# A change to a kernel

A Trainium2 kernel in raw Bass. Each change is traced through the code before it is run; then its result is given, and at the end why.

## The inputs

From the reference program:

~~~python
D_MODEL = 1024
BATCH = 1
SEQ = 512
DEPTH = 1
PLE_DIM = 256
ATTN_HEADS = 8
ATTN_KV_HEADS = 2
ATTN_HEAD_DIM = 64
ATTN_GROUPS = ATTN_HEADS // ATTN_KV_HEADS
WINDOW = 128
ATTN_BLOCK = 128
ROPE_THETA = 10000.0
DN_HEADS = 4
DN_HEAD_DIM = 128
DN_CONV = 4
DN_CHUNK = 64
D_FF = 4 * D_MODEL
EPS = 1e-6
ATTN_Q = ATTN_HEADS * ATTN_HEAD_DIM
ATTN_KV = ATTN_KV_HEADS * ATTN_HEAD_DIM
DN_W = DN_HEADS * DN_HEAD_DIM
MIX_WIDTH = ATTN_Q + DN_W
SPLIT_SIZES = (ATTN_Q, ATTN_KV, ATTN_KV, DN_W, DN_W, DN_W, DN_W, DN_HEADS, DN_HEADS)
D_IN = sum(SPLIT_SIZES)
CONV_CH = 3 * DN_W
RET_HEADS = 4
RET_DK = 128
RET_DV = 256
RET_CHUNK = 128
DIFF_HEADS = 4
DIFF_DK = 128
DIFF_DV = 256
Q_BLOCK = 128
N_GROUPS = 4
EXPERTS_PER_GROUP = 8
N_EXPERTS = 32
TOP_K = 2
D_EXPERT = 512
MOE_BLOCK = 128
RET_QK = 512
RET_V = 1024
DIFF_QK = 1024
DIFF_V = 1024
IN_OFFSETS = (512, 1024, 2048, 3072, 4096, 5120, 6144, 7168)
D_IN_2 = 8192
_drawn_inputs = setup_inputs
def setup_inputs(seed=0):
    out = dict(first_inputs(seed))
    for name, value in second_inputs(seed + 1).items():
        if name != "x":
            out[name + "_2"] = value
    return out
def setup_inputs(seed=0):
    import zlib
    import numpy as np
    out = dict(_drawn_inputs(seed))
    spreads = {}
    factors = {'sinks': 4.029,
     'norm_ple': 12.241,
     'lam_k2_2': 2.759,
     'diff_norm_2': 3.633,
     'b_router_expert_2': 3.697,
     'norm_final_2': 8.466,
     'b_router_group_2': 3.398}
    for name, (base, spread) in spreads.items():
        noise = np.random.default_rng([zlib.crc32(name.encode()), seed]).standard_normal(out[name].shape)
        drawn = base * np.exp(spread * noise) if base else spread * noise
        out[name] = __import__('jax').numpy.asarray(drawn.astype(out[name].dtype))
    for name, factor in factors.items():
        out[name] = (out[name] * factor).astype(out[name].dtype)
    return out
~~~

## The kernel

This version passes the check below. Parts that the changes do not touch are left out, as marked.

~~~python
from contextlib import ExitStack
import numpy as np
import concourse.bass as bass
from concourse import mybir
F32 = mybir.dt.float32
F32R = mybir.dt.float32r
I32 = mybir.dt.int32
ALU = mybir.AluOpType
ACT = mybir.ActivationFunctionType
AX = mybir.AxisListType.X
P = 128
D = 1024
T = 512
KT = D // P
# ... lines 15 to 23 left out
NG, EPG, NE, DE = 4, 8, 32, 512
# ... lines 25 to 29 left out
CHUNK = 2048
# ... lines 31 to 83 left out
        self.sem, self.names = sem, names
    def at(self, name, unit=0):
        return self.sem, unit * len(self.names) + self.names.index(name) + 1
def build(nc, IN, out):
    ctx = ExitStack()
    with ctx:
        names = {}
        def sem(name):
            return ctx.enter_context(nc.semaphore(name))
# ... lines 93 to 103 left out
        def place(name, at, shape, dtype=F32):
            n = int(np.prod(shape[1:]))
            assert at + n <= slab_floats, (name, at + n)
            names[name] = nc.alloc_sbuf_tensor_at(name, shape, dtype, offset=base + 4 * at)
            return names[name]
        o_raw = 0
        o_whi = o_raw + RAW * CHUNK
        o_wlo = o_whi + PAIR * CHUNK
        o_h = o_wlo + PAIR * CHUNK
# ... lines 113 to 117 left out
        raw = place("raw", o_raw, [P, RAW, CHUNK])
        whi = place("whi", o_whi, [P, PAIR, CHUNK], F32R)
        wlo = place("wlo", o_wlo, [P, PAIR, CHUNK], F32R)
# ... lines 121 to 150 left out
        def unit(w, c0, cols=T, rows=(4, 4), done=None, on=None):
            u, at, mine = len(unit_chunks), 0, []
            if done is None:
                where = on if on is not None else 1 - unit_side[-1] if unit_side else 0
                unit_nth.append(unit_side.count(where))
                unit_side.append(where)
            for i, r in enumerate(rows):
                src = w[at * P:(at + r) * P, c0:c0 + cols].rearrange("(k p) n -> p k n", p=P)
                at += r
                mine.append(len(chunks))
                chunks.append((src, r, cols))
                if i < len(rows) - 1:
# ... lines 163 to 168 left out
        def load_chunk(sp, n):
            if n >= RAW:
                sp.wait_ge(split_done, n - RAW + 1)
            src, r, cols = chunks[n]
            dst = raw[:, n % RAW, 0:r * cols].rearrange("p (k n) -> p k n", n=cols)
            sp.dma_start(dst, src).then_inc(raw_full[n % RAW], 16)
        def split_chunk(pool, n):
            _, rows, cols = chunks[n]
            w, r, s = rows * cols, n % RAW, n % PAIR
# ... lines 178 to 184 left out
        def chunk_high(act, n):
            _, rows, cols = chunks[n]
            w, r, s = rows * cols, n % RAW, n % PAIR
# ... lines 188 to 191 left out
        def chunk_low(dve, n):
            _, rows, cols = chunks[n]
            w, r, s = rows * cols, n % RAW, n % PAIR
# ... lines 195 to 205 left out
        def linear(pe, u, a, feature_major=True, ready=None, between=None, inside=(), only=None, free=None):
# ... lines 207 to 210 left out
            for i, n in enumerate(mine):
                _, rows, cols = chunks[n]
                if only is not None and i != only:
                    k0 += rows
                    continue
                pe.wait_ge(split_done, n + 1)
                wh = whi[:, n % PAIR, 0:rows * cols].rearrange("p (k n) -> p k n", n=cols)
                wl = wlo[:, n % PAIR, 0:rows * cols].rearrange("p (k n) -> p k n", n=cols)
                for m in range(4):
                    c = slice(m * P, m * P + P)
                    if k0 == 0 and nth(u) >= 1:
                        pe.wait_ge(lin_free[side(u)], 4 * nth(u) - 3 + m)
                    if k0 == 0 and free is not None and m in free:
                        pe.wait_ge(*free[m])
                    for k in range(rows):
                        kk = k0 + k
                        if ready is not None and m == 0 and ready[1] + kk >= 0:
# ... lines 228 to 241 left out
                if k0 == 0 and between is not None:
                    between()
                k0 += rows
        def linear_tile(pe, u, a, m):
            hi, lo = a
            n, = unit_chunks[u]
            c = slice(m * P, m * P + P)
# ... lines 249 to 252 left out
            wh = whi[:, n % PAIR, 0:CHUNK].rearrange("p (k n) -> p k n", n=T)
            wl = wlo[:, n % PAIR, 0:CHUNK].rearrange("p (k n) -> p k n", n=T)
# ... lines 255 to 257 left out
        w_in = IN["w_in"][0]
# ... lines 259 to 261 left out
        U_kv = unit(w_in, W_AK, cols=2 * P, done=(kv_full, 7))
# ... lines 263 to 267 left out
        w_o = IN["w_o"][0]
        U_wa = [unit(w_o[0:T, :], c, rows=(4,), on=0) for c in (0, T)]
        U_wo = [unit(w_o[T:D, :], c, rows=(4,)) for c in (0, T)]
        PHASE["wo"] = len(chunks)
        w_up, w_down = IN["w_up"][0], IN["w_down"][0]
        U_mlp = []
        for quarter in range(4):
            ups = [unit(w_up, quarter * D + c) for c in (0, T)]
            downs = [unit(w_down[quarter * D:quarter * D + D, :], c) for c in (0, T)]
# ... lines 277 to 279 left out
        for c in (0, T):
            U_proj.append(unit(IN["w_ple_proj"][0], c, rows=(2,)))
            U_gate.append(unit(IN["w_ple_gate"][0], c))
        ple_end = len(chunks)
        w2 = IN["w_in_2"][0]
# ... lines 285 to 289 left out
        for c in (0, T):
            U_gr.append(unit(w2, W_GR + c))
            U_ro.append(unit(IN["w_ret_o_2"][0], c))
# ... lines 293 to 307 left out
        for part in range(2):
            for i in range(2):
                at = part * 4 * P
                chunks.append((IN["w_diff_o_2"][0][at:at + 4 * P, T * i:T * i + T].rearrange("(k p) n -> p k n", p=P), 4, T))
                if part == 0:
# ... lines 313 to 316 left out
        U_out = [unit(IN["w_out_2"][0], c) for c in (0, T)]
# ... lines 318 to 335 left out
        def squares(act, i, ready, tiles=range(KT), by=None):
            for k in tiles:
# ... lines 338 to 340 left out
                nc.scalar.activation(norm_sq[:, k % 2, :], hT[:, k, :], ACT.Square,
                                     scale=D ** -0.5 if by is None else by[:, k:k + 1]).then_inc(nrm_sq, 1)
# ... lines 343 to 358 left out
        def scale_tiles(dve, gain, shift=None, halfway=None):
            at = 8 * n_split[0]
            n_split[0] += 1
            def low(k):
                dve.wait_ge(nrm_hi, at + k + 1)
                hi = xhi[:, k, :].bitcast(F32)
                if shift is None:
# ... lines 366 to 370 left out
            for k in range(KT):
                if k == 5 and halfway is not None:
# ... lines 373 to 380 left out
        def high_tiles(act, j, shift=None):
            for k in range(KT):
                act.wait_ge(nrm_t, 8 * j + k + 1)
                if shift is None:
# ... lines 385 to 397 left out
        x_tok = place("x_tok", o_yhi, [P, TT, D])
# ... lines 399 to 466 left out
        inv_l, inv_a, inv_t = (quad(n, o_c + 2048 * i) for i, n in enumerate(("inv_l", "inv_a", "inv_t")))
        kbg, v_beta, k_end, a_qk = (quad(n, o_c + 2048 * (3 + i)) for i, n in enumerate(("kbg", "v_beta", "k_end", "a_qk")))
# ... lines 469 to 499 left out
        def residual_tile(dve, u, r, m, norm=None, gain=None):
            dve.wait_ge(lin_full, 4 * u + m + 1)
            if gain is None:
# ... lines 503 to 507 left out
            if norm is not None and r >= 2:
# ... lines 509 to 514 left out
        def blocks_in(eng, which):
            for b in which:
                at = slice(B * b, B * b + B)
                eng.dma_start(low16[at], tri_l[at, :, at].rearrange("j q i -> q j i")).then_inc(l_in, 16)
        def blocks_back(eng, k, dst, done):
            for b in range(NB):
                at = slice(B * b, B * b + B)
# ... lines 522 to 536 left out
        ada_acc = place("ada_acc", o_arena + 5120, [P, 6 * D])
        ada_at = (o_arena + 4096, o_arena + 5120 + 6 * D, o_arena + 5120 + 7 * D)
        ada_w = [place(f"ada_w{i}", ada_at[i], [P, D]) for i in range(3)]
        mlp_relu, mlp_hi, mlp_sq, mlp_ready = (early(n) for n in ("mlp_relu", "mlp_hi", "mlp_sq", "mlp_ready"))
        ADA = 6 * KT
        def ada_load(act, s):
# ... lines 543 to 546 left out
            k, part = s // 6, s % 6
            act.dma_start(ada_w[s % 3][:], IN["w_ada_2"][0][k * P:k * P + P, part * D:part * D + D]).then_inc(ada_in[s % 3], 16)
        def ada_step(dve, s):
            if s >= ADA:
                return
            k, part = s // 6, s % 6
            dve.wait_ge(ada_in[s % 3], 16 * (s // 3 + 1))
            acc, c = ada_acc[:, part * D:part * D + D], vec[:, v_c + k:v_c + k + 1]
# ... lines 555 to 579 left out
        def mod_out(dve, full, c0, n, at, scaled=None):
            dve.wait_ge(mod_full, full)
            nc.vector.tensor_tensor(mod[:, c0:c0 + n], at, vec[:, v_bada + c0:v_bada + c0 + n], ALU.add).then_inc(mod_done, 1)
            if scaled is not None:
# ... lines 584 to 588 left out
        mod_hold = nc.dram_tensor("mod_hold", [P, 3 * D], F32).ap()
# ... lines 590 to 606 left out
        rv = place("rv", o_ret + 4096, [P, TT, D])
# ... lines 608 to 614 left out
        def rotary_dve(dve, u, x, first):
            low, high = slice(0, P // 2), slice(P // 2, P)
            for m in range(4):
                n = first + m
# ... lines 619 to 636 left out
        y_rows = nc.dram_tensor("y_rows", [BLOCKS * P, D], F32).ap()
        y_blank = sem("y_blank")
        def rows_blank(sp, blocks, src=None):
            for i in blocks:
                sp.dma_start(y_rows[i * P:i * P + P, :], (hT if src is None else src)[:, 0:D // T, :].rearrange("p k n -> p (k n)")).then_inc(y_blank, 16)
# ... lines 642 to 644 left out
        with phase() as block:
            @block.sync
            def _(sp):
                sp.dma_start(cbase[:], IN["k_base"][:, 0:4 * P]).then_inc(consts_in, 16)
                for t in range(TT):
                    sp.dma_start(x_tok[:, t, :], IN["x"][0, t * P:t * P + P, :]).then_inc(x_in[t], 16)
                stream_in(sp, PHASE["win"] - 6)
                sp.dma_start(a_log[:], IN["a_log"][0].partition_broadcast(P)).then_inc(ab_in, 16)
                sp.dma_start(dt_bias[:], IN["dt_bias"][0].partition_broadcast(P)).then_inc(ab_in, 16)
                sp.dma_start(c_attn[:], IN["k_attn"]).then_inc(attn_c, 16)
                sp.dma_start(sinks[:], IN["sinks"][0].partition_broadcast(P)).then_inc(sink_in, 16)
                sp.dma_start(c_delta[:, 0:P], IN["k_delta"][:, 0:P]).then_inc(d_c, 16)
                sp.dma_start(c_delta[:, P:], IN["k_delta"][:, (1 + FIRST) * P:]).then_inc(d_c, 16)
# ... lines 658 to 672 left out
                sp.dma_start(mod_hold, ada_acc[:, 3 * D:]).then_inc(mod_kept, 16)
                sp.dma_start(p_tok[:], IN["p"][0, 0].rearrange("(t p) n -> p t n", p=P)).then_inc(p_in, 16)
                stream_in(sp, ple_end)
                sp.wait_ge(ple_mul, KT)
                sp.dma_start(c_rot[:], IN["k_mix2"][:, 0:2 * P]).then_inc(rot_in, 16)
                sp.dma_start(inv_freq[:], IN["k_mix2"][:, 2 * P + RH * T:2 * P + RH * T + 8]).then_inc(rot_in, 16)
                sp.dma_start(pos_i[:], IN["positions_2"][0].partition_broadcast(P)).then_inc(pos_in, 16)
# ... lines 680 to 682 left out
                for h in range(RH):
                    if h >= 2:
                        sp.wait_ge(ret_mask, TT * (h - 1))
                    sp.dma_start(decay[:, h % 2, :], IN["k_mix2"][:, 2 * P + h * T:2 * P + h * T + T]).then_inc(decay_in[h % 2], 16)
# ... lines 687 to 715 left out
            def _(pe):
# ... lines 717 to 736 left out
                for i, u in enumerate(U_dn):
# ... lines 738 to 752 left out
                for half, n in enumerate(kv_chunks):
# ... lines 754 to 763 left out
                    for t in range(TT):
                        c = slice(t * P, t * P + P)
# ... lines 766 to 794 left out
                def scores(i):
# ... lines 796 to 800 left out
                    for j in range(4):
                        h = 4 * g + j
                        r = slice(AHD * (h % 2), AHD * (h % 2) + AHD)
# ... lines 804 to 819 left out
                for i, (n, g) in enumerate(AU):
# ... lines 821 to 839 left out
                def rows(c):
# ... lines 841 to 881 left out
                rows(0)
                turn_out(len(AU) - 1)
                rows(1)
                betas(0)
                betas(1)
                rows(2)
                rows(3)
# ... lines 889 to 996 left out
                for quarter, (ups, downs) in enumerate(U_mlp):
                    for i, u in enumerate(ups):
# ... lines 999 to 1004 left out
                    for i, u in enumerate(downs):
# ... lines 1006 to 1061 left out
            def _(act):
                at = 0
                for name, n in vec_parts:
                    flat = IN[name]
# ... lines 1066 to 1069 left out
                act.dma_start(conv_rows[:], IN["conv_w"][0].rearrange("j (r c) -> (j r) c", c=P)).then_inc(vecs_in, 16)
# ... lines 1071 to 1073 left out
                for t in range(TT):
# ... lines 1075 to 1077 left out
                    nc.scalar.activation(norm_x[:].rearrange("p a n -> p (a n)"), x_tok[:, t, :], ACT.Square, scale=D ** -0.5,
# ... lines 1079 to 1092 left out
                for i, u in enumerate(U_dn):
# ... lines 1094 to 1155 left out
                for c in range(TT):
                    for i, (dst, col) in enumerate(((v_beta, beta[:, c, :]), (k_end, g_col[:, 2, c]))):
# ... lines 1158 to 1165 left out
                for q, (s, c) in enumerate(STEPS):
# ... lines 1167 to 1212 left out
                for i, u in enumerate(mlp_units):
# ... lines 1214 to 1238 left out
                for i in range(2):
# ... lines 1240 to 1245 left out
                    if i == 0:
# ... lines 1247 to 1250 left out
                        nc.scalar.activation(both_col, both_col, ACT.Ln, scale=1.0 / D).then_inc(both_made, 1)
# ... lines 1252 to 1278 left out
                tokens_out(act, U_rv[1], rv[:, :, T:D])
# ... lines 1280 to 1289 left out
            def _(dve):
# ... lines 1291 to 1312 left out
                for i, u in enumerate(U_dn):
                    for n, tap in enumerate((3, 2, 1, 0)):
# ... lines 1315 to 1453 left out
                for i in range(1, B):
                    dve.wait_ge(sub_dve, 2 * i)
                    part = prod16[:, 0:i * i].rearrange("p (j k) -> p j k", k=i)
                    nc.vector.scalar_tensor_tensor(part, inv16[:, 0:i, 0:i], -1.0,
                                                   low16[:, 0:i, i].unsqueeze(1).to_broadcast([P, i, i]), ALU.mult, ALU.mult).then_inc(sub_dve, 1)
                    dve.wait_ge(sub_dve, 2 * i + 1)
                    ins = nc.vector.tensor_reduce(inv16[:, 0:i, i], part, AX, ALU.add)
# ... lines 1461 to 1481 left out
                for q, (s, c) in enumerate(STEPS):
# ... lines 1483 to 1546 left out
                for i, u in enumerate(mlp_units):
# ... lines 1548 to 1626 left out
                for part in TWO_PI:
                    own(nc.vector.scalar_tensor_tensor(r, turns, -float(part), r, ALU.mult, ALU.add))
# ... lines 1629 to 1656 left out
        def mix_act(act, gates, outs):
            for i, u in enumerate(gates):
# ... lines 1659 to 1663 left out
        fq, fk, fv = (place(n, o_ret + 2048 * i, [P, 4, T]) for i, n in enumerate(("fq", "fk", "fv")))
# ... lines 1665 to 1705 left out
        mod_g2 = place("mod_g2", o_yhi, [P, D])
        mod_ffn = place("mod_ffn", o_arena + 10368, [P, 2 * D])
# ... lines 1708 to 1715 left out
        with phase() as block:
            @block.sync
            def _(sp):
# ... lines 1719 to 1726 left out
                sp.dma_start(mod_ffn[:], mod_hold[:, 0:2 * D]).then_inc(mod_in, 16)
                sp.dma_start(w_r[:, :, 0:NG], IN["w_router_group_2"][0].rearrange("(k p) n -> p k n", p=P)).then_inc(router_in, 16)
                sp.dma_start(w_r[:, :, NG:], IN["w_router_expert_2"][0].rearrange("(k p) n -> p k n", p=P)).then_inc(router_in, 16)
                sp.dma_start(b_r[:, 0:NG], IN["b_router_group_2"][0:1, :].partition_broadcast(P)).then_inc(router_in, 16)
                sp.dma_start(b_r[:, NG:], IN["b_router_expert_2"][0:1, :].partition_broadcast(P)).then_inc(router_in, 16)
# ... lines 1732 to 1741 left out
            def _(pe):
                def gate_piece(half, m, part):
                    n = gd_chunks[half][part]
                    pe.wait_ge(split_done, n + 1)
                    if part == 0:
# ... lines 1747 to 1752 left out
                    c = slice(m * P, m * P + P)
                    for k in range(4):
                        kk = 4 * part + k
                        last = three(ps[:, gate_bank(m), :], wh[:, k, c], wl[:, k, c], xhi[:, kk, :], xlo[:, kk, :], kk == 0, kk == KT - 1)
                    if part == 1:
# ... lines 1758 to 1760 left out
                def attention(half):
# ... lines 1762 to 1801 left out
                    for j, (hl, n) in enumerate(dif_units):
# ... lines 1803 to 1853 left out
            def _(act):
# ... lines 1855 to 1860 left out
                def attention(half):
# ... lines 1862 to 1872 left out
                    for j, (hl, n) in enumerate(dif_units):
# ... lines 1874 to 1931 left out
            def _(dve):
                def attention(half):
# ... lines 1934 to 1946 left out
                    for j, (hl, n) in enumerate(dif_units):
# ... lines 1948 to 1976 left out
                for i, u in enumerate(U_ro):
# ... lines 1978 to 2009 left out
                for n in range(4, KT):
                    merge(n)
                    if n > 4:
                        merged_low(n - 1)
                merged_low(KT - 1)
                dve.wait_ge(h_back, 16)
                residual(dve, U_out[0], 0, mod[:, 16:24], norm=5)
                residual(dve, U_out[1], 4, mod[:, 16:24], norm=5)
                mod_out(dve, 3, 24, 16, ps[:, 4 * side(U_out[0]) + 1, 0:16], (32, v_ffn))
        K2 = 2
        NOV = BLOCKS - NE + 1
        MAIN_PAD = 2 * T + P
        o_d = o_xlo
        norm_t = place("norm_t", o_arena, [P, KT, T])
        ffn_scaled, ffn_ready = sem("ffn_scaled"), sem("ffn_ready")
        logit = place("logit", o_d, [P, TT, NG + NE])
        picked = place("picked", o_d + 160, [P, TT, EPG, NG])
        r_a = place("r_a", o_d + 288, [P, TT, EPG])
        r_eq = place("r_eq", o_d + 320, [P, TT, EPG])
        r_el = place("r_el", o_d + 352, [P, K2, TT, EPG])
        hot_g = place("hot_g", o_d + 416, [P, TT, NG])
        hot_e = place("hot_e", o_d + 432, [P, K2, TT, EPG])
        hot = place("hot", o_d + 496, [P, K2, TT, NE])
        both = place("both", o_d + 752, [P, TT, NE])
        slot = place("slot", o_d + 880, [P, TT, NE])
        r_prod = place("r_prod", o_d + 1008, [P, K2, TT, NE])
        r_s = place("r_s", o_d + 1264, [P, 6, TT])
        n_e = place("n_e", o_d + 1288, [P, 8, NE])
        n_cmp = place("n_cmp", o_d + 1544, [P, NE, TT - 1])
        n_tab = place("n_tab", o_d + 1640, [1, 2, NOV, NE])
        n_cnt = place("n_cnt", o_d + 2152, [1, 4, NOV])
        less8 = place("less8", o_d + 2184, [P, TT, EPG])
        over = place("over", o_d + 2216, [P, TT, NE])
        c_moe = place("c_moe", o_d + 2944, [P, EPG + NE + 2 * T])
        idx8, idx_e, cols_row = c_moe[:, 0:EPG], c_moe[:, EPG:EPG + NE], c_moe[:, EPG + NE:EPG + NE + 2 * T]
        r_one = place("r_one", o_d + 4016, [P, NE])
        o_disp = o_arena + 8192
        dest = place("dest", o_keep + 4 * P, [P, K2, TT])
        dest_i = place("dest_i", o_keep + 4 * P + 8, [P, K2, TT], I32)
        weight = place("weight", o_keep + 4 * P + 16, [P, K2, TT])
        pos = place("pos", o_keep + 4 * P + 24, [P, K2, TT])
        T_L, T_E, T_N = NE + NOV, NE + NOV + 1, NE + NOV + 1 + NOV
        table = place("table", o_keep + 4 * P + VEC, [1, 64], I32)
        ridx = place("ridx", o_d + 2560 + 16, [P, 64], I32)
        ridx_f = place("ridx_f", o_d + 2560 + 80, [P, 64])
        row_gone = place("row_gone", o_d + 2560 + 144, [P, NE])
        p_col = place("p_col", o_d + 2560 + 176, [P, 8])
        row_at = place("row_at", o_d + 2560 + 184, [P, 8], I32)
        x_res = place("x_res", o_xhi, [P, TT, D])
        hm_hi = place("hm_hi", o_yhi, [P, TT, D], F32R)
        hm_lo = place("hm_lo", o_ylo, [P, TT, D], F32R)
        member = place("member", o_arena + 4096, [P, TT, 2 * T], F32R)
        xs = place("xs", o_disp, [P, KT, MAIN_PAD])
        rt_in, rt_full, rt_rank, rt, rt_exp = (sem(n) for n in ("rt_in", "rt_full", "rt_rank", "rt", "rt_exp"))
        tok_full, tok_hi, tok_lo, res_full, res_done = (sem(n) for n in ("tok_full", "tok_hi", "tok_lo", "res_full", "res_done"))
        member_one, member_two, xs_full, xs_done, xs_pad = (sem(n) for n in ("member_one", "member_two", "xs_full", "xs_done", "xs_pad"))
        n_rt = [0]
        mark = {}
        SPREAD = (0, 2, 4, 5, 6, 3, 7)
        def tok_bank(n):
            return 2 + n % 6
        MS = 6
        m_raw = [place(f"m_raw{c}", o_raw + c * CHUNK, [P, CHUNK]) for c in range(MS)]
# ... lines 2073 to 2080 stand in the diff
        def by_row(x, k):
# ... lines 2082 to 2103 stand in the diff
            def _(pool):
                pool.wait_ge(ffn_scaled, KT)
                nc.gpsimd.memset(xs[:, :, 2 * T:MAIN_PAD], 0.0).then_inc(xs_pad, 1)
            @block.vector
            def _(dve):
                v = nc.vector
                def step(ins):
                    ins.then_inc(rt, 1)
                    n_rt[0] += 1
                    dve.wait_ge(rt, n_rt[0])
                def wide(col, n):
                    return col.unsqueeze(2).to_broadcast([P, TT, n])
                def first_best(values, best, n, out, temp, eq):
                    step(v.tensor_tensor(eq, values, wide(best, n), ALU.is_equal))
                    step(v.tensor_tensor(eq, eq, less8[:, :, 0:n], ALU.mult))
                    step(v.tensor_reduce(temp, eq, AX, ALU.min))
                    step(v.tensor_tensor(out, less8[:, :, 0:n], wide(temp, n), ALU.is_equal))
                def token_low(n):
                    dve.wait_ge(tok_hi, n + 1)
                    half = slice(n % 2 * T, n % 2 * T + T)
                    v.tensor_tensor(by_row(hm_lo[:, n // 2, half], 4), by_feature(ps[:, tok_bank(n), :], 4),
                                    by_row(hm_hi[:, n // 2, half].bitcast(F32), 4), ALU.subtract).then_inc(tok_lo, 1)
                def chosen(of, out):
                    step(v.tensor_tensor(r_prod[:], hot[:], of.unsqueeze(1).to_broadcast([P, K2, TT, NE]), ALU.mult))
                    step(v.tensor_reduce(out.rearrange("p k t -> p (k t)"), r_prod[:].rearrange("p k t e -> p (k t) e"), AX, ALU.add))
                for k in range(KT):
                    v.scalar_tensor_tensor(norm_t[:, k, :], hT[:, k, :], mod[:, 32 + k:33 + k], norm_r[:], ALU.mult,
                                           ALU.mult).then_inc(ffn_scaled, 1)
                dve.wait_ge(rt_in, 16 * 2)
                dve.wait_ge(router_in, 16 * 4)
                step(v.memset(r_one[:], 1.0))
                step(v.tensor_scalar(less8[:], idx8.unsqueeze(1).to_broadcast([P, TT, EPG]), -float(EPG), None, ALU.add))
                dve.wait_ge(rt_full, 1)
                logits = ps[:, 0:TT, 0:NG + NE]
                group = logit[:, :, 0:NG]
                step(v.tensor_tensor(logit[:], logits, b_r[:].unsqueeze(1).to_broadcast([P, TT, NG + NE]), ALU.add))
                mark["logit"] = n_rt[0]
                step(v.tensor_reduce(r_s[:, 0, :], group, AX, ALU.max))
                step(v.tensor_tensor(r_a[:, :, 0:NG], group, wide(r_s[:, 0, :], NG), ALU.subtract))
                mark["less"] = n_rt[0]
                first_best(group, r_s[:, 0, :], NG, hot_g[:], r_s[:, 1, :], r_eq[:, :, 0:NG])
                step(v.tensor_tensor(picked[:], logit[:, :, NG:].rearrange("p t (g j) -> p t j g", g=NG),
                                     hot_g[:].unsqueeze(2).to_broadcast([P, TT, EPG, NG]), ALU.mult))
                step(v.tensor_reduce(r_el[:, 0], picked[:], AX, ALU.add))
                step(v.tensor_reduce(r_s[:, 2, :], r_el[:, 0], AX, ALU.max))
                first_best(r_el[:, 0], r_s[:, 2, :], EPG, hot_e[:, 0], r_s[:, 1, :], r_eq[:])
                step(v.scalar_tensor_tensor(r_el[:, 1], hot_e[:, 0], NEG, r_el[:, 0], ALU.mult, ALU.add))
                step(v.tensor_reduce(r_s[:, 3, :], r_el[:, 1], AX, ALU.max))
                step(v.tensor_tensor(r_s[:, 4, :], r_s[:, 3, :], r_s[:, 2, :], ALU.subtract))
                mark["gap"] = n_rt[0]
                first_best(r_el[:, 1], r_s[:, 3, :], EPG, hot_e[:, 1], r_s[:, 1, :], r_eq[:])
                for k in range(K2):
                    step(v.tensor_tensor(hot[:, k].rearrange("p t (g j) -> p t g j", g=NG),
                                         hot_g[:].unsqueeze(3).to_broadcast([P, TT, NG, EPG]),
                                         hot_e[:, k].unsqueeze(2).to_broadcast([P, TT, NG, EPG]), ALU.mult))
                step(v.tensor_tensor(both[:], hot[:, 0], hot[:, 1], ALU.add))
                mark["both"] = n_rt[0]
                for n in range(5):
                    token_low(n)
# ... lines 2163 to 2170 left out
                def member_first(t, half):
                    cols = slice(half * T, half * T + T)
                    v.tensor_scalar(member[:, t, cols], cols_row[:, cols], pos[:, 0, t:t + 1], None, ALU.is_equal).then_inc(member_one, 1)
                def member_second(t, half):
                    cols = slice(half * T, half * T + T)
                    dve.wait_ge(member_one, TT * half + t + 1)
                    v.scalar_tensor_tensor(member[:, t, cols], cols_row[:, cols], pos[:, 1, t:t + 1], member[:, t, cols].bitcast(F32),
# ... lines 2178 to 2232 left out
                for s in range(4):
                    dve.wait_ge(m_split, s + 1)
                    v.tensor_tensor(m_lo[s][:], m_raw[s][:], m_hi[s][:].bitcast(F32), ALU.subtract).then_inc(m_low, 1)
# ... lines 2236 to 2238 left out
            def _(pe):
# ... lines 2240 to 2256 left out
                    last.then_inc(res_full, 1)
                for n in range(4):
                    residuals(n)
                pe.wait_ge(router_in, 16 * 4)
                for k in range(KT):
                    pe.wait_ge(ffn_ready, k + 1)
                    for t in range(TT):
                        last = nc.tensor.matmul(ps[:, t, 0:NG + NE], norm_t[:, k, t * P:t * P + P], w_r[:, k, :], start=k == 0, stop=k == KT - 1)
                last.then_inc(rt_full, 1)
                for n in range(4, 2 * TT):
                    residuals(n)
                for n in range(6):
                    tokens(n)
                pe.wait_ge(rt, mark["both"])
                for t in range(TT):
                    for s in range(t + 1):
                        nc.tensor.matmul(ps[:, 1, 256 + t * NE:256 + t * NE + NE], tri_strict if s == t else ones, both[:, s, :],
                                         start=s == 0, stop=s == t)
                for s in range(TT):
                    last = nc.tensor.matmul(ps[:, 1, 256 + TT * NE:256 + TT * NE + NE], ones, both[:, s, :], start=s == 0, stop=s == TT - 1)
                last.then_inc(rt_rank, 1)
                for n in range(6, 2 * TT):
                    tokens(n)
                pe.wait_ge(tok_lo, 6)
                for d in range(2 * KT):
                    half, f = d // KT, d % KT
                    if d == 4:
                        pe.wait_ge(tok_lo, 2 * TT)
                    if d >= 7:
                        pe.wait_ge(xs_done, d - 6)
                    for t in range(TT):
                        if f == 0:
                            pe.wait_ge(member_two, TT * half + t + 1)
                        for src in (hm_hi, hm_lo):
                            last = nc.tensor.matmul(ps[:, SPREAD[d % 7], :], src[:, t, f * P:f * P + P], member[:, t, half * T:half * T + T],
                                                    start=t == 0 and src is hm_hi, stop=t == TT - 1 and src is hm_lo)
                    last.then_inc(xs_full, 1)
            @block.scalar
            def _(act):
                for k in range(KT):
                    act.wait_ge(ffn_scaled, k + 1)
                    nc.scalar.activation(norm_t[:, k, :], norm_t[:, k, :], ACT.Identity, bias=mod[:, 24 + k:25 + k]).then_inc(ffn_ready, 1)
                def token_high(n):
                    act.wait_ge(tok_full, n + 1)
                    nc.scalar.activation(by_row(hm_hi[:, n // 2, n % 2 * T:n % 2 * T + T], 4), by_feature(ps[:, tok_bank(n), :], 4), ACT.Copy).then_inc(tok_hi, 1)
                for n in range(2 * TT):
                    act.wait_ge(res_full, n + 1)
                    nc.scalar.activation(x_res[:, n // 2, n % 2 * T:n % 2 * T + T], ps[:, 4 + n % 4, :], ACT.Copy).then_inc(res_done, 1)
                act.wait_ge(rt, mark["less"])
                nc.scalar.activation(r_a[:, :, 0:NG], r_a[:, :, 0:NG], ACT.Exp).then_inc(rt_exp, 1)
                for n in range(6):
                    token_high(n)
                act.wait_ge(rt, mark["gap"])
                nc.scalar.activation(r_s[:, 4, :], r_s[:, 4, :], ACT.Exp).then_inc(rt_exp, 1)
                for n in range(6, 2 * TT):
                    token_high(n)
                act.wait_ge(xs_pad, 1)
                for d in range(2 * KT):
                    half, f = d // KT, d % KT
                    act.wait_ge(xs_full, d + 1)
# ... lines 2317 to 2323 stand in the diff
                        nc.scalar.activation(xt_hi[:], xs[:, :, 0:P], ACT.Copy).then_inc(xt_h, 1)
        late_ctx.close()
        hid = place("hid", o_d, [P, DE])
        ht_hi = place("ht_hi", o_d + 512, [P, DE // P, P], F32R)
        ht_lo = place("ht_lo", o_d + 1024, [P, DE // P, P], F32R)
        y_out = place("y_out", o_d + 1536, [P, D])
        fin_s = place("fin_s", o_d + 2560, [P, 3, TT])
        row_set, y_free, gated, h_made = (sem(n) for n in ("row_set", "y_free", "gated", "h_made"))
        h_turned, ht_h, ht_l, y_made, y_stored = (sem(n) for n in ("h_turned", "ht_h", "ht_l", "y_made", "y_stored"))
        GATE, UP, HT, YB = 0, 1, 2, 4
        def blocks_count(eng):
            return eng.value_load(table[0:1, T_N:T_N + 1], min_val=0, max_val=BLOCKS - NE) + NE
        def first_token(eng, b):
            return eng.value_load(table[0:1, bass.ds(b, 1)], min_val=0, max_val=2 * T)
        def seen(b, o):
            return 6 * b + (o + 1)
        def hidden_rows(b):
            return ps[:, b, :].rearrange("p (a q k) -> p a k q", a=2, k=2)
        y_got = place("y_got", o_raw, [P, TT, K2, D])
        fin_t = place("fin_t", o_raw + K2 * TT * D, [P, TT, D])
        g_row = place("g_row", o_raw + K2 * TT * D + TT * D, [P, 2, D])
        got = [sem(f"got{t}") for t in range(TT)]
        gain_in, g_full, fin_sq, fin_rstd, out_done = (sem(n) for n in ("gain_in", "g_full", "fin_sq", "fin_rstd", "out_done"))
        fin = Steps(sem("fin"), "sum", "gate", "add")
        fin_out, fin_inv = sem("fin_out"), sem("fin_inv")
        scaled0 = sem("scaled0")
# ... lines 2350 to 2370 stand in the diff
                with sp.Fori(2, NE) as b:
                    round_of(b, b, b - 1)
                n = blocks_count(sp)
# ... lines 2374 to 2389 stand in the diff
                for t in range(TT):
                    sp.wait_ge(fin_out, t + 1)
                    sp.dma_start(out[0, t * P:t * P + P, :], fin_t[:, t, :]).then_inc(out_done, 16)
                sp.wait_ge(out_done, 16 * TT)
            @block.gpsimd
            def _(pool):
                def rows_stored(b):
                    nc.gpsimd.tensor_copy(row_at[:, 0:1], ridx[:, bass.ds(b, 1)]).then_inc(row_set, 1)
                    pool.wait_ge(row_set, b + 1)
                    pool.wait_ge(y_made, b + 2)
                    nc.gpsimd.tensor_tensor(p_col[:, 2:3], p_col[:, 0:1], p_col[:, 1:2], ALU.add)
                    nc.gpsimd.indirect_dma_start(y_rows, bass.IndirectOffsetOnAxis(ap=row_at[:, 0:1], axis=0), y_out[:], None,
                                                 bounds_check=BLOCKS * P - 1, oob_is_err=False).then_inc(y_stored, 16)
                    pool.wait_ge(y_stored, b * 16 + 16)
                    nc.gpsimd.tensor_tensor(p_col[:, 3:4], p_col[:, 0:1], p_col[:, 1:2], ALU.add).then_inc(y_free, 1)
                with pool.Fori(0, NE - 1) as b:
                    rows_stored(b)
                n = blocks_count(pool)
                with pool.Fori(NE, BLOCKS) as b:
                    with pool.If(b < n):
                        rows_stored(b - 1)
                rows_stored(n - 1)
                for t in range(TT):
                    for k in range(K2):
                        nc.gpsimd.indirect_dma_start(y_got[:, t, k, :], None, y_rows, bass.IndirectOffsetOnAxis(ap=dest_i[:, k, t:t + 1], axis=0)).then_inc(got[t], 16)
            @block.tensor
            def _(pe):
                def product(b, o, banks, lhs_hi, lhs_lo, part):
                    pe.wait_ge(m_low, seen(b, o))
                    s, rows = o % MS, CHUNK // (T * len(banks))
                    for k in range(rows):
                        kk = part * rows + k
                        for j, bk in enumerate(banks):
                            cols = slice((k * len(banks) + j) * T, (k * len(banks) + j) * T + T)
                            last = three(ps[:, bk, :], lhs_hi[:, kk, :], lhs_lo[:, kk, :], m_hi[s][:, cols],
                                         m_lo[s][:, cols], kk == 0, kk == 2 * rows - 1)
                    last.then_inc(m_used, 1)
                def gate_up(b, o):
                    pe.wait_ge(xt_l, b + 1)
                    for i in range(2):
                        product(b, o + i, (GATE,), xt_hi, xt_lo, i)
                    for i in range(2):
                        product(b, o + 2 + i, (UP,), xt_hi, xt_lo, i)
                def turn(b):
                    pe.wait_ge(h_made, b)
                    for k in range(DE // P):
                        last = nc.tensor.transpose(ps[:, HT, k * P:k * P + P], hid[:, k * P:k * P + P], ident)
                    last.then_inc(h_turned, 1)
                def down(b, o):
                    pe.wait_ge(ht_l, b)
                    pe.wait_ge(y_made, b)
                    for i in range(2):
                        product(b, o + i, (YB, YB + 1), ht_hi, ht_lo, i)
                def round_of(b):
                    turn(b)
                    pe.wait_ge(gated, b)
                    gate_up(b, -2)
                    down(b, 2)
                gate_up(0, 0)
                with pe.Fori(1, NE) as b:
                    round_of(b)
                n = blocks_count(pe)
                with pe.Fori(NE, BLOCKS) as b:
                    with pe.If(b < n):
                        round_of(b)
                turn(n)
                down(n, -2)
                pe.wait_ge(mod_in, 32)
                mod_sums(pe, mod_g2, 0, KT, HT + 4).then_inc(mod_full, 1)
                pe.wait_ge(mod_done, 4)
                for k in range(KT):
                    last = nc.tensor.matmul(ps[:, k // 4, k % 4 * P:k % 4 * P + P], mod[:, 40 + k:41 + k].to_broadcast([P, P]), ident,
                                            start=True, stop=True)
                last.then_inc(g_full, 1)
            @block.scalar
# ... lines 2465 to 2471 stand in the diff
                    act.wait_ge(m_used, seen(b, up))
                    nc.scalar.activation(xt_hi[:], xs[:, :, bass.ds(start, P)], ACT.Copy).then_inc(xt_h, 1)
                def gate(b, o):
                    act.wait_ge(m_used, seen(b, o))
                    nc.scalar.activation(hid[:].rearrange("p (a k q) -> p a k q", a=2, k=2), hidden_rows(GATE), ACT.Silu).then_inc(gated, 1)
                def hidden_high(b):
                    act.wait_ge(h_turned, b)
                    nc.scalar.activation(ht_hi[:], ps[:, HT, :].rearrange("p (k n) -> p k n", n=P), ACT.Copy).then_inc(ht_h, 1)
                def rows_out(b, used):
                    act.wait_ge(m_used, used)
                    act.wait_ge(y_free, b + 1)
                    nc.scalar.activation(y_out[:], ps[:, YB:YB + 2, :].rearrange("p b n -> p (b n)"), ACT.Copy).then_inc(y_made, 1)
                def round_of(b, up=-5):
                    if up == -5:
                        for o in (-2, -1):
                            high(b, o, 16 * b)
                    input_high(b, up)
                    for o in (0, 1):
                        high(b, o, 16 * b + 16)
                    hidden_high(b)
                    if up == -5:
                        rows_out(b - 2, seen(b - 1, 3))
                    for o in (2, 3):
                        high(b, o, 16 * b + 16)
                    gate(b, -1)
                nc.scalar.activation(fin_s[:, 0, 0:1], zero_col, ACT.Silu)
                for o in (-2, -1):
                    high(1, o, 16)
                gate(0, 1)
                round_of(1, -3)
                with act.Fori(2, NE) as b:
                    round_of(b)
                n = blocks_count(act)
                with act.Fori(NE, BLOCKS) as b:
                    with act.If(b < n):
                        round_of(b)
                for o in (-2, -1):
                    high(n, o, 16 * n)
                hidden_high(n)
                rows_out(n - 2, seen(n - 1, 3))
                rows_out(n - 1, seen(n, -1))
                nc.scalar.activation(fin_s[:, 1, 0:1], eps_col, ACT.Sqrt)
                act.wait_ge(g_full, 1)
                nc.scalar.activation(g_row[:, 0, :], ps[:, 0:2, :].rearrange("p b n -> p (b n)"), ACT.Copy).then_inc(g_full, 1)
                for t in range(TT):
                    act.wait_ge(got[t], 16 * K2)
                    nc.scalar.activation(y_got[:, t, 0, :], y_got[:, t, 0, :], ACT.Identity, scale=weight[:, 0, t:t + 1]).then_inc(scaled0, 1)
                def token_squares(t):
                    act.wait_ge(*fin.at("add", t))
                    nc.scalar.activation(fin_t[:, t, :], x_res[:, t, :], ACT.Square, accum_out=fin_s[:, 0, t:t + 1]).then_inc(fin_sq, 1)
                for t in range(TT):
                    token_squares(t)
                    act.wait_ge(fin_sq, t + 1)
                    nc.scalar.activation(fin_s[:, 2, t:t + 1], fin_s[:, 0, t:t + 1], ACT.Sqrt, bias=eps_col, scale=1.0 / D).then_inc(fin_rstd, 1)
            @block.vector
            def _(dve):
                def low(b, o):
                    dve.wait_ge(m_split, seen(b, o))
                    s = o % MS
                    nc.vector.tensor_tensor(m_lo[s][:], m_raw[s][:], m_hi[s][:].bitcast(F32), ALU.subtract).then_inc(m_low, 1)
                def input_low(b):
                    start = first_token(dve, b)
                    dve.wait_ge(xt_h, b + 1)
                    nc.vector.tensor_tensor(xt_lo[:], xs[:, :, bass.ds(start, P)], xt_hi[:].bitcast(F32), ALU.subtract).then_inc(xt_l, 1)
                def hidden(b, up=-5):
                    dve.wait_ge(gated, b)
                    dve.wait_ge(m_used, seen(b, up))
# ... lines 2539 to 2590 left out
def kernel(**inputs):
# ... lines 2592 to 2599 left out
    out = nc.dram_tensor("out_dram", (1, T, D), F32, kind="ExternalOutput").ap()
# ... lines 2601 to 2603 left out
~~~

## The check

Each version is built for the chip and then run in the instruction-level simulator with its race detector on. The run must end, and the outputs must be finite and agree with the reference within bounds. A version can fail by a data race, a semaphore race, a deadlock, NaN or inf, wrong values, a read of memory that it has not written, or a refusal by the build. The simulator fills memory that was never written with NaN and refuses most reads of bytes that still belong to an earlier tile.

## Change 1, to the kernel above

~~~diff
--- before.py
+++ after.py
@@ -2073,8 +2073,8 @@
         m_lo = [place(f"m_lo{c}", o_raw + c * CHUNK, [P, CHUNK], F32R) for c in range(MS)]
         hi_at = (o_arena, o_arena + 2048, o_h, o_h + 2048, o_arena + 4096, o_arena + 6144)
         m_hi = [place(f"m_hi{c}", hi_at[c], [P, CHUNK], F32R) for c in range(MS)]
-        m_in = [sem(f"m_in{c}") for c in range(MS)]
-        GATE_C, UP_C, DOWN_C = 0, 2, 4
+        m_pair = [place(f"m_pair{c}", o_raw + 2 * c * CHUNK, [P, 2, CHUNK]) for c in range(MS // 2)]
+        m_in = [sem(f"m_in{c}") for c in range(MS // 2)]
         xt_hi = place("xt_hi", o_raw + MS * CHUNK, [P, KT, P], F32R)
         xt_lo = place("xt_lo", o_raw + MS * CHUNK + D, [P, KT, P], F32R)
         m_split, m_low, m_used, xt_h, xt_l = (sem(n) for n in ("m_split", "m_low", "m_used", "xt_h", "xt_l"))
@@ -2082,22 +2082,20 @@
             return x.rearrange("p (k q) -> p k q", k=k)
         def by_feature(x, k):
             return x.rearrange("p (q k) -> p k q", k=k)
-        def load_expert(sp, e, c, s):
-            which, part = c // 2, c % 2
+        def load_expert(sp, e, which, j):
             name = ("w_exp_gate_2", "w_exp_up_2", "w_exp_down_2")[which]
-            rows, cols = (4, DE) if which < 2 else (2, D)
-            first = e if isinstance(e, int) else None
-            rows_of = slice(part * rows * P, (part + 1) * rows * P)
-            w = IN[name][0][first:first + 1, rows_of, :] if first is not None else IN[name][0][bass.ds(e, 1), rows_of, :]
-            sp.dma_start(m_raw[s][:], w.rearrange("e (p k) n -> p (e k n)", p=P)).then_inc(m_in[s], 16)
+            w = IN[name][0][e:e + 1, :, :] if isinstance(e, int) else IN[name][0][bass.ds(e, 1), :, :]
+            k = 4 if which < 2 else 2
+            sp.dma_start(m_pair[j][:].rearrange("p a (k n) -> p a k n", k=k),
+                         w.rearrange("e (a p k) n -> p (e a) k n", a=2, p=P, k=k)).then_inc(m_in[j], 16)
         with phase() as block:
             @block.sync
             def _(sp):
                 sp.dma_start(c_moe[:, 0:EPG + NE], IN["k_moe"][:, 0:EPG + NE]).then_inc(rt_in, 16)
                 sp.dma_start(cols_row, IN["k_moe"][:, EPG + NE:]).then_inc(rt_in, 16)
                 sp.wait_ge(y_blank, 16 * BLOCKS)
-                for s, (e, c) in enumerate(((0, GATE_C), (0, GATE_C + 1), (0, UP_C), (0, UP_C + 1), (1, GATE_C), (1, GATE_C + 1))):
-                    load_expert(sp, e, c, s)
+                for j, (e, which) in enumerate(((0, 0), (0, 1), (1, 0))):
+                    load_expert(sp, e, which, j)
                 for s in late_sems:
                     sp.sem_clear(s)
             @block.gpsimd
@@ -2317,7 +2315,7 @@
                     nc.scalar.activation(xs[:, f, half * T:half * T + T], ps[:, SPREAD[d % 7], :], ACT.Copy).then_inc(xs_done, 1)
                     if d in (1, 3, 5, 7):
                         s = d // 2
-                        act.wait_ge(m_in[s], 16)
+                        act.wait_ge(m_in[s // 2], 16)
                         nc.scalar.activation(m_hi[s][:], m_raw[s][:], ACT.Copy).then_inc(m_split, 1)
                     if d == KT:
                         act.wait_ge(xs_done, KT)
@@ -2350,21 +2348,16 @@
         with phase() as block:
             @block.sync
             def _(sp):
-                def load(e, c, b, o):
-                    sp.wait_ge(m_used, seen(b, o - 6))
-                    load_expert(sp, e, c, o % MS)
+                def load(e, which, b, o):
+                    sp.wait_ge(m_used, seen(b, o + 1 - 6))
+                    load_expert(sp, e, which, (o % MS) // 2)
                 def first_round():
-                    for i in range(2):
-                        load(1, UP_C + i, 1, i)
-                    for i in range(2):
-                        load(0, DOWN_C + i, 1, 2 + i)
+                    load(1, 1, 1, 0)
+                    load(0, 2, 1, 2)
                 def round_of(b, e, before):
-                    for i in range(2):
-                        load(e, GATE_C + i, b, i - 2)
-                    for i in range(2):
-                        load(e, UP_C + i, b, i)
-                    for i in range(2):
-                        load(before, DOWN_C + i, b, 2 + i)
+                    load(e, 0, b, -2)
+                    load(e, 1, b, 0)
+                    load(before, 2, b, 2)
                 def over_expert(b):
                     return sp.value_load(table[0:1, bass.ds(b + (T_E - NE), 1)], min_val=0, max_val=NE - 1)
                 first_round()
@@ -2374,16 +2367,12 @@
                 with sp.Fori(NE, BLOCKS) as b:
                     with sp.If(b < n):
                         e = over_expert(b)
-                        for i in range(2):
-                            load(e, GATE_C + i, b, i - 2)
-                        for i in range(2):
-                            load(e, UP_C + i, b, i)
+                        load(e, 0, b, -2)
+                        load(e, 1, b, 0)
                         before = sp.value_load(table[0:1, bass.ds(b + (T_L - NE), 1)], min_val=0, max_val=NE - 1)
-                        for i in range(2):
-                            load(before, DOWN_C + i, b, 2 + i)
+                        load(before, 2, b, 2)
                 final = sp.value_load(table[0:1, bass.ds(n + (T_L - NE), 1)], min_val=0, max_val=NE - 1)
-                for i in range(2):
-                    load(final, DOWN_C + i, n, i - 2)
+                load(final, 2, n, -2)
                 sp.dma_start(mod_g2[:], mod_hold[:, 2 * D:]).then_inc(mod_in, 16)
                 sp.wait_ge(m_used, seen(n, -3))
                 sp.dma_start(g_row[:, 1, :], IN["norm_final_2"].unsqueeze(0).partition_broadcast(P)).then_inc(gain_in, 16)
@@ -2465,7 +2454,7 @@
             def _(act):
                 def high(b, o, landed):
                     s = o % MS
-                    act.wait_ge(m_in[s], landed)
+                    act.wait_ge(m_in[s // 2], landed)
                     nc.scalar.activation(m_hi[s][:], m_raw[s][:], ACT.Copy).then_inc(m_split, 1)
                 def input_high(b, up):
                     start = first_token(act, b)
~~~

### Trace

1. The hunks, in order.
- Hunk 1 adds `m_pair0..2`, shape `[P, 2, CHUNK]`, at `o_raw + 2*c*CHUNK`; `m_in` shrinks from 6 semaphores to 3; `GATE_C, UP_C, DOWN_C` go.
- Hunk 2 makes `load_expert` move a whole weight matrix in one DMA into `m_pair[j]`, +16 on `m_in[j]`; the six preloads become three.
- Hunk 3: the routing-phase ScalarE wait becomes `m_in[s // 2]`, 16.
- Hunk 4: `load` waits on `m_used` at `seen(b, o + 1 - 6)` and fills pair `(o % MS) // 2`; `first_round` and `round_of` issue one load per pair.
- Hunk 5: the same for the overflow rounds and the final down load.
- Hunk 6: `high` waits on `m_in[s // 2]`, `landed`.

2. Placement. `m_pair[j]` covers floats `o_raw + 4096j` to `+4096j + 4095`, which are `m_raw[2j]` and `m_raw[2j+1]` (also `m_lo` of those slots). Pair 2 ends at `o_raw + 6*CHUNK`, where `xt_hi` begins. No new space is taken. The readers still name `m_raw[s]` while the DMA writes under `m_pair[j]`. Could that be refused as another tile's bytes? These are raw allocations through `alloc_sbuf_tensor_at` at fixed offsets. The writer of every byte that `m_raw[s]` reads is the new DMA, and the read stands behind that DMA's semaphore. How the simulator attributes bytes between overlapping names, the Trainium skill does not say. One printed line bears on it: `m_hi[s]` and `m_lo[s]` are read under their own names, but `ins`-level aliasing across names appears in `dve ... tensor_tensor(m_lo[s][:], m_raw[s][:], ...)`, where `m_lo` overwrites `m_raw` bytes, so ownership of these bytes changes name every round. After that write the bytes are `m_lo`'s and are read as `m_lo`; after a DMA they were `m_raw`'s and were read as `m_raw`. So in the passing code every printed read uses the name of the last writer.

3. Under the change the last writer's name is `m_pair[j]` and the first reader is `nc.scalar.activation(m_hi[s][:], m_raw[s][:], ACT.Copy)` at `d == 1`, `s = 0`. No remaining line writes under `m_raw`: its only writer was the removed `sp.dma_start(m_raw[s][:], ...)`. The check refuses most reads of bytes that still belong to an earlier tile, meaning reads through a tensor whose bytes were last written as another. `m_raw0` here is read without ever being written under its name, and the bytes are `m_pair0`'s. Is there a printed cross-name read in the passing code? `x_res` at `o_xhi`, `hm_hi` at `o_yhi`, `norm_t`, `y_got` at `o_raw` and `fin_t` are each written under their own name before being read. `whi`, `wlo` and `raw` are disjoint. `rows_blank` reads `hT` or `src` under a written name. None contradicts ownership by name. This suspicion stays open and points to a refused read.

4. Layout. Gate weight is `[D, DE] = [1024, 512]`. Old part `a`: rows `512a..512a+511`, `(p k)` with k = 4, so row = 512a + 4p + k, 2048 floats per partition. New: `(a p k)` with a=2, p=128, k=4 gives row = 512a + 4p + k, landing at `m_pair[j][p, a, 512k + n]`. Same bytes. Down is `[512, 1024]`: row = 256a + 2p + k, k=2, n=1024, with 2*128*2 = 512 rows. Both sides have shape `[128, 2, k, n]`. The SBUF side takes partitions from dim 0 alone and steps `a` by 2048 elements inside the row; `(e a)` groups a size-1 `e`. Each DRAM run is 8 KiB contiguous, 256 descriptors in all. Values match.

5. Preloads. `(0,0)` goes to pair 0 (slots 0,1 gate of expert 0), `(0,1)` to pair 1 (up of 0), `(1,0)` to pair 2 (gate of 1), as the old list had. Each `m_in[j]` reaches 16. The routing wait for s = 0,1 is `m_in[0] >= 16`, for s = 2,3 `m_in[1] >= 16`. One DMA per semaphore is in flight, so 16 means all landed, as the Trainium skill's "DMA: Bandwidth & Descriptors" states for the full count. The removed waits on `m_in[1]`, `m_in[3]` of the old numbering are covered.

6. Slot reuse. `m_used` counts products: `gate_up(0, 0)` gives 1 to 4 (slots 0..3), round 1 gives 5,6 (slots 4,5), 7,8 (slots 0,1), 9,10 (slots 2,3). `load(1, 1, 1, 0)` waits `seen(1, -5) = 6 - 4 = 2`: both products on slots 0,1 are done. `load(0, 2, 1, 2)` waits `seen(1, -3) = 4`, pair 1. Round b=2: o=-2 gives `-2 % 6 = 4`, pair 2, wait `seen(2, -7) = 6`; o=0 waits 8; o=2 waits 10. Round b=31: waits 180, 182, 184, the later slot of each pair in round 30. Each product followed `m_low`, which followed `m_split`, so both engine reads of the raw bytes precede the overwrite. The new wait equals the old wait for the second slot, so the overwrite is ordered.

7. Deadlock? The first slot's load is now delayed to product 2 instead of 1. Product 2 needs `m_low >= 2`, which came from the routing phase. For round 2 pair 2, products 5,6 need `high(1, -2)`, `high(1, -1)` on `m_in[2] >= 16`, met by the preload. In round b, product `seen(b-1, -1)` needs only loads issued earlier on the queue. `high(b, 0)` and `high(b, 1)` are adjacent on ScalarE, and products `seen(b-1, 0)`, `seen(b-1, 1)` depend on ScalarE work of round b-1. No cycle forms.

8. `m_in` counts. Pair 2: preload 16, round 2 gives 32, round b gives 16b, matching `high(b, o, 16 * b)`. Pair 0: preload 16, round 1 gives 32 = `16*1 + 16`, round b gives `16b + 16`; pair 1 likewise. Final: `load(final, 2, n, -2)` takes pair 2 to 16n, read by `high(n, o, 16 * n)`, and waits `seen(n, -7) = seen(n-1, -1)`. Can a later increment meet an earlier wait? The next DMA on `m_in[j]` is issued only after `m_used` passes both products, which follow both `high` waits. The waits are unambiguous. `late_sems` is defined in lines left out.

9. Tail. `y_got` at `o_raw` is written by GpSimd after `rows_stored(n - 1)`, which waits `y_made`, behind `m_used >= seen(n, -1)`; the final load landed before that. `sp.wait_ge(m_used, seen(n, -3))` is unchanged.

10. Weighing. Layout, semaphore counts, slot reuse and liveness close in steps 4 to 9. What remains is step 3: `m_raw[s]` has lost its only writer, and the bytes it reads were written as `m_pair[j]`. That read happens on every schedule, first at `activation(m_hi[0], m_raw[0], Copy)` in the routing phase. If the simulator tracks bytes by address only, the version passes, the read being closed by `act.wait_ge(m_in[s // 2], 16)`. The stated refusal of another tile's bytes makes a refused read the likelier forecast.

Verdict before the run: it reads memory that it has not written, or goes out of bounds (chance of passing: 33 in 100).

### Result

The version read memory that it had not written, or went out of bounds.

~~~text
RuntimeError: Attempt to read data for sbuf tensor m_raw0_10560 (id: 150) accessed memory that's potentially conflicting with
  - m_pair0_10578 (line 107, 
~~~

## Trying a fix

Step 3 found this fault: the message's reader `m_raw0_10560` (id 150) is its `m_raw[0]`, and the conflicting `m_pair0_10578` is the new DMA's destination. Line 107 lies in `place`; the message is cut there. Every `m_raw[s]` reader needs the `m_pair` name.

~~~diff
--- before.py
+++ after.py
@@ -2070,9 +2070,9 @@
             return 2 + n % 6
         MS = 6
-        m_raw = [place(f"m_raw{c}", o_raw + c * CHUNK, [P, CHUNK]) for c in range(MS)]
+        m_pair = [place(f"m_pair{c}", o_raw + 2 * c * CHUNK, [P, 2, CHUNK]) for c in range(MS // 2)]
         m_lo = [place(f"m_lo{c}", o_raw + c * CHUNK, [P, CHUNK], F32R) for c in range(MS)]
         hi_at = (o_arena, o_arena + 2048, o_h, o_h + 2048, o_arena + 4096, o_arena + 6144)
         m_hi = [place(f"m_hi{c}", hi_at[c], [P, CHUNK], F32R) for c in range(MS)]
-        m_pair = [place(f"m_pair{c}", o_raw + 2 * c * CHUNK, [P, 2, CHUNK]) for c in range(MS // 2)]
+        m_raw = [m_pair[c // 2][:, c % 2, :] for c in range(MS)]
         m_in = [sem(f"m_in{c}") for c in range(MS // 2)]
         xt_hi = place("xt_hi", o_raw + MS * CHUNK, [P, KT, P], F32R)
~~~

Each `m_raw[s]` becomes a view of the pair that the DMA fills, so both ScalarE copies and both VectorE subtractions read under the writer's name, at unchanged addresses and counts. The new risk is that `m_lo[0]` takes half of `m_pair[0]` while the other half is still to be read; ownership kept by bytes allows that. A hidden second fault in the later phase is possible, but the waits add up. Chance of passing: 84 in 100.

The patched version passed the check.

The run confirms the naming fault and the forecast's byte ownership: VectorE writes `m_lo[0]` over half of `m_pair[0]` and then reads the other half for slot 1. The accesses, addresses and waits stay the failing version's, so the patch satisfies the simulator's ownership rule without altering the work; it was not run on a chip. No part of the change is given up. Slicing `m_pair` at each reader would serve too.

## Why change 1 failed

The rule comes from the check and the message: the simulator refuses most reads through one allocation of bytes that another wrote last. Before the change, `sp.dma_start(m_raw[s][:], ...)` wrote under the readers' own name and so protected them.

By the code only the checker objects (not run on a chip): the bytes are the intended ones, and `act.wait_ge(m_in[s // 2], 16)` orders the read.

The trace in hindsight. Step 3 decided it, and the result settles the doubt of steps 2 and 10: the simulator tells allocations apart, not only addresses. The patched version passes with the counts of steps 6 and 8 unchanged. Step 3's survey of `hT` and `src` rested on left-out lines. The trace named no second fault, and the run of the patched version showed none.

To carry over. When a change adds a second fixed-offset allocation over existing SBUF bytes and moves a write onto it, list every reader of what that write leaves there and check that each reads through the tensor now written, or a slice of it, because this simulator refuses most reads through the other allocation even when a semaphore orders them.
